# A change to a kernel

A Trainium2 kernel in raw Bass. Each change is traced through the code before it is run; then its result is given, and at the end why.

## The inputs

From the reference program:

~~~python
D_MODEL = 1024
BATCH = 1
SEQ = 2048
DEPTH = 1
CONV_WIDTH = D_MODEL
CONV_K = 3
MLA_HEADS = 8
QK_NOPE = 128
QK_ROPE = 64
V_HEAD = 128
Q_LORA = 384
KV_LORA = 256
MLA_WIDTH = MLA_HEADS * V_HEAD
ROPE_THETA = 10000.0
Q_BLOCK = 128
EPS = 1e-6
_SEGMENTS = [CONV_WIDTH, CONV_WIDTH, CONV_WIDTH, CONV_WIDTH,
             Q_LORA, KV_LORA, QK_ROPE, MLA_WIDTH,
             D_MODEL, D_MODEL]
N_IN = int(sum(_SEGMENTS))
SPLIT_POINTS = [int(v) for v in np.cumsum(_SEGMENTS)[:-1]]
kernel_name = "hybrid_conv_mla_gated_merge"
_drawn_inputs = setup_inputs
def setup_inputs(seed: int = 0) -> dict:
    key = jax.random.key(seed)
    ks = jax.random.split(key, 20)
    f32 = jnp.float32
    def w(k, shape, fan_in):
        return jax.random.normal(k, shape, f32) * (fan_in ** -0.5)
    def gain(k, shape):
        return 1.0 + 0.01 * jax.random.normal(k, shape, f32)
    x = jax.random.normal(ks[0], (BATCH, SEQ, D_MODEL), f32)
    c = jax.random.normal(ks[1], (BATCH, D_MODEL), f32)
    positions = jnp.broadcast_to(jnp.arange(SEQ, dtype=jnp.int32)[None, :], (BATCH, SEQ))
    return {
        "x": x,
        "c": c,
        "positions": positions,
        "w_ada": w(ks[2], (DEPTH, D_MODEL, 3 * D_MODEL), D_MODEL) * 0.1,
        "b_ada": 0.01 * jax.random.normal(ks[3], (DEPTH, 3 * D_MODEL), f32),
        "g_pre": gain(ks[4], (DEPTH, D_MODEL)),
        "w_in": w(ks[5], (DEPTH, D_MODEL, N_IN), D_MODEL),
        "conv_w": w(ks[6], (DEPTH, CONV_K, CONV_WIDTH), CONV_K),
        "w_conv_out": w(ks[7], (DEPTH, CONV_WIDTH, D_MODEL), CONV_WIDTH),
        "g_q": gain(ks[8], (DEPTH, Q_LORA)),
        "w_uq": w(ks[9], (DEPTH, Q_LORA, MLA_HEADS * (QK_NOPE + QK_ROPE)), Q_LORA),
        "g_kv": gain(ks[10], (DEPTH, KV_LORA)),
        "w_ukv": w(ks[11], (DEPTH, KV_LORA, MLA_HEADS * (QK_NOPE + V_HEAD)), KV_LORA),
        "w_mla_out": w(ks[12], (DEPTH, MLA_WIDTH, D_MODEL), MLA_WIDTH),
        "w_out": w(ks[13], (DEPTH, D_MODEL, D_MODEL), D_MODEL),
        "g_post": gain(ks[14], (DEPTH, D_MODEL)),
    }
def setup_inputs(seed=0):
    import zlib
    import numpy as np
    out = dict(_drawn_inputs(seed))
    spreads = {}
    factors = {'b_ada': 5.474,
     'g_pre': 8.0,
     'g_q': 22.993,
     'w_uq': 6.15,
     'g_kv': 24.445,
     'w_ukv': 3.416,
     'w_mla_out': 3.444,
     'g_post': 64.0}
    for name, (base, spread) in spreads.items():
        noise = np.random.default_rng([zlib.crc32(name.encode()), seed]).standard_normal(out[name].shape)
        drawn = base * np.exp(spread * noise) if base else spread * noise
        out[name] = __import__('jax').numpy.asarray(drawn.astype(out[name].dtype))
    for name, factor in factors.items():
        out[name] = (out[name] * factor).astype(out[name].dtype)
    return out
~~~

## The kernel

This version passes the check below. Parts that the changes do not touch are left out, as marked.

~~~python
from contextlib import ExitStack
import numpy as np
import concourse.bass as bass
from concourse import mybir
P = 128
SEQ, D = 2048, 1024
KD = D // P
CH = 512
NCH = SEQ // CH
SB = SEQ // P
HEADS, NOPE, ROPE, VD = 8, 128, 64, 128
Q_LORA, KV_LORA = 384, 256
KQ, KKV = Q_LORA // P, KV_LORA // P
# ... lines 14 to 16 left out
SCALE = float((NOPE + ROPE) ** -0.5)
HALF = ROPE // 2
MASKED = -3.0e38
N_LAT = 6
N_CONV = 4 * KD
N_GATES = 3 * KD
N_PROJ = N_LAT + N_CONV + N_GATES
T_ADA = N_PROJ
T_QR = T_ADA + KD
T_V = T_QR + HEADS // 2
T_K = T_V + KKV
T_Q = T_K + HEADS
T_MERGE = T_Q + HEADS
PER_CHUNK = 3 * KD
RAW = 4
# ... lines 32 to 57 left out
def chunk(s):
    return slice(s * CH, (s + 1) * CH)
# ... lines 60 to 65 left out
PT = 3
def head_plan(last):
    plan, waiting, done = [], [], [0] * 4
    after_turn = []
# ... lines 70 to 86 left out
    def row(nxt, r):
# ... lines 88 to 93 left out
        after_turn[:0] = late
    def flush():
        while after_turn:
            plan.extend(after_turn.pop(0))
    for g in range(4):
        nxt = g == 3
        if g == 0:
# ... lines 101 to 107 stand in the diff
        steps(g, SPREAD[g][0])
        for i in range(4):
            r = i if nxt else 4 * (g + 1) + i
            if not (nxt and last):
                row(nxt, r)
                if r == 15 and not last:
                    after_turn += [[("fetch", "k", 0)], [("fetch", "q", 0), ("fetch", "r", 0)]]
# ... lines 115 to 122 left out
def width_of(t):
    if T_QR <= t < T_V or T_Q <= t < T_MERGE:
        return KQ * P
    if T_K <= t < T_Q:
        return KKV * P
    return 1024
# ... lines 129 to 143 left out
WA_LOADS = ((0, 1), (1, 2), (2, 4), (4, 6), (6, 8))
U_SSQ = N_LAT
U_CONV = U_SSQ + 2
U_GATES = U_CONV + N_CONV
N_UNITS = U_GATES + N_GATES
M0 = N_LAT + N_GATES
G_QR, G_V = 0, HEADS // 2
G_K = G_V + SB // 2
G_Q = G_K + HEADS
G_UNITS = G_Q + HEADS
def build(nc, x, xt, cst, pos, b_gate, g_post, wada, w1, wqr, wv, wk, wq, wm, out):
    with ExitStack() as ctx:
        sem = lambda name: ctx.enter_context(nc.semaphore(name))
        sems = lambda name, n: [sem(f"{name}{i}") for i in range(n)]
        dram = lambda name, shape: nc.dram_tensor(name, shape, F32)
        psum = ctx.enter_context(nc.psum_tensor("psum", [P, 8, CH], F32))
        base = (nc.sbuf_base + 63) // 64 * 64
        def at(name, kib, shape, dt=F32):
            return nc.alloc_sbuf_tensor_at(name, [P] + list(shape), dt, offset=base + int(kib * 1024))
        w_raw = at("w_raw", 0, [RAW, 1024])
        w_hi = at("w_hi", 16, [2, 1024], F32R)
        w_lo = at("w_lo", 24, [2, 1024], F32R)
# ... lines 166 to 182 left out
        R = 34.5
# ... lines 184 to 189 left out
        stage = at("stage", R + 144, [2, SEQ])
# ... lines 191 to 199 left out
        masked = at("masked", R + 164, [2, CH])
        ang = at("ang", R + 144, [CH])
        pos_i = at("pos_i", R + 146, [CH], I32)
        turns = at("turns", R + 148, [CH])
        s_half = at("s_half", R + 150, [CH])
        tab = at("tab", R + 152, [3, CH])
        qn_hi = at("qn_hi", R, [KQ, SEQ], F32R)
# ... lines 207 to 217 stand in the diff
        rope_b = at("rope_b", R + 88, [SEQ])
        cos_t = at("cos_t", R + 124, [SEQ])
        sin_t = at("sin_t", R + 132, [SEQ])
        q_hi = at("q_hi", R, [SEQ], F32R)
        q_lo = at("q_lo", R + 8, [SEQ], F32R)
        v_hi = at("v_hi", R + 16, [SEQ], F32R)
        v_lo = at("v_lo", R + 24, [SEQ], F32R)
        sz = at("sz", R + 44, [2, CH])
        k_hi = at("k_hi", R + 48, [SEQ], F32R)
        k_lo = at("k_lo", R + 56, [SEQ], F32R)
        qr_s = at("qr_s", R + 64, [SEQ], F32R)
        kr_hi = at("kr_hi", R + 96, [SEQ], F32R)
        kr_lo = at("kr_lo", R + 104, [SEQ], F32R)
        a_raw = [at(f"a_raw{i}", R + (80, 88, 112)[i], [SEQ]) for i in range(3)]
# ... lines 232 to 247 left out
        sq_t = at("sq_t", R + 160, [2, CH])
        lat_d = dram("lat_d", (N_LAT, P, SEQ))
        r_d = dram("r_d", (2, SEQ))
        tab_d = dram("tab_d", (3, P, CH))
        y_d = dram("y_d", (KD, P, SEQ))
        gate_d = dram("gate_d", (N_GATES, P, SEQ))
        qr_d = dram("qr_d", (HEADS // 2, P, SEQ))
# ... lines 255 to 261 stand in the diff
        settled = sem("settled")
        x_in = sems("x_in", KD)
        wa_in = sems("wa_in", len(WA_LOADS))
        ready = sem("ready")
# ... lines 266 to 286 left out
        w_in = sems("w_in", RAW)
        whi = sem("whi")
        wlo = sem("wlo")
        p_full = sem("p_full")
        p_free = sems("p_free", 8)
        lat_sq = sem("lat_sq")
        lat_add = sem("lat_add")
        r_ready = sem("r_ready")
        r_out = sem("r_out")
        u_zero = sem("u_zero")
        cv_step = sem("cv_step")
# ... lines 298 to 311 stand in the diff
        nrm_lo = sem("nrm_lo")
        nrm_lo_g = sem("nrm_lo_g")
        ct_in = sem("ct_in")
        ra_in = sem("ra_in")
        rp_step = sem("rp_step")
        rp_out = sem("rp_out")
        a_in = sems("a_in", 3)
        kr_hi_r = sem("kr_hi_r")
        kr_lo_r = sem("kr_lo_r")
        fk_hi = sem("fk_hi")
        fk_lo = sem("fk_lo")
        fq_hi = sem("fq_hi")
        fq_lo = sem("fq_lo")
        fr_hi = sem("fr_hi")
        fr_lo = sem("fr_lo")
        fv_hi = sem("fv_hi")
        fv_lo = sem("fv_lo")
        s_full = sem("s_full")
        s_free = sems("s_free", NCH)
# ... lines 331 to 336 left out
        t_free = sems("t_free", PT)
        pt_hi_r = sem("pt_hi_r")
        pv_done = sem("pv_done")
        sz_in = sems("sz_in", 2)
        o_ready = sem("o_ready")
        o_out = sems("o_out", 2)
# ... lines 343 to 352 left out
        x_t_in = sems("x_t_in", 2)
# ... lines 354 to 357 left out
        out_done = sems("out_done", 2)
# ... lines 359 to 369 left out
        def _(sp):
            def settle():
                sp.sem_inc(settled, 1)
            def load_w(t, src, width, before):
                if before is not None:
                    sp.wait_ge(wlo, before)
                sp.dma_start(w_raw[:, t % RAW, 0:width], src).then_inc(w_in[t % RAW], 16)
            def load_tile(t):
                if t < T_QR:
                    src = w1[t]
                elif t < T_V:
                    src = wqr[t - T_QR]
                elif t < T_K:
                    src = wv[t - T_V]
                elif t < T_Q:
                    src = wk[t - T_K]
                elif t < T_MERGE:
# ... lines 387 to 392 stand in the diff
                sp.dma_start(pos_i[c * HALF:(c + 1) * HALF, :],
                             pos[:, chunk(c)].to_broadcast([HALF, CH])).then_inc(pos_in, 16)
            def load_wa(n):
                ks = slice(*WA_LOADS[n])
                sp.dma_start(wa[:, ks, :], wada[ks].rearrange("k p n -> p k n")).then_inc(wa_in[n], 16)
# ... lines 398 to 401 left out
            for n in range(2, len(WA_LOADS)):
                load_wa(n)
            for t in range(RAW):
# ... lines 405 to 423 stand in the diff
            with sp.Fori(0, KD) as i:
                for j in range(4):
                    t = N_LAT + j + RAW
                    load_w(t, w1[4 * i + t], 1024, 4 * i + (t - RAW + 1))
                sp.wait_ge(y_ready, 4 * i + 8)
                sp.dma_start(y_d[i], cv[:]).then_inc(y_out, 16)
            with sp.Fori(0, N_GATES // 4) as i:
# ... lines 431 to 456 stand in the diff
                    return tab_d[a].rearrange("(c f) t -> f c t", c=NCH)
                sp.dma_start(cos_t[rows, :].rearrange("p (c t) -> p c t", c=NCH), turned(0)).then_inc(ct_in, 16)
                sp.dma_start(sin_t[rows, :].rearrange("p (c t) -> p c t", c=NCH),
                             turned(2 if j % 2 == 0 else 1)).then_inc(ct_in, 16)
            def rope_load(n):
                src = lat_d[N_LAT - 1] if n == 0 else qr_d[n - 1]
                if n == 0:
                    sp.wait_ge(nrm_hi, (KQ + KKV) * NCH)
# ... lines 465 to 472 stand in the diff
                    sp.dma_start(rope_b[HALF * j:HALF * (j + 1), :],
# ... lines 474 to 480 stand in the diff
                elif g == G_V:
                    load_tile(T_V + RAW)
                    load_tile(T_V + 1 + RAW)
                elif g >= G_K:
                    load_tile(T_K + g - G_K + RAW)
                if g < G_V:
                    dst = qr_d[g]
                elif g < G_K:
                    b = 2 * (g - G_V)
                    dst = v_d[b:b + 2].rearrange("b p n -> p b n")
                elif g < G_Q:
# ... lines 492 to 534 stand in the diff
                if not last:
                    sp.wait_ge(fq_lo, NCH * h + NCH)
                    settle()
                    load_q(h + 1)
                    sp.wait_ge(fr_lo, NCH * h + NCH)
                    settle()
                    load_qr(pair, half)
                    sp.wait_ge(fv_lo, NCH * h + NCH)
                    load_k(h + 1)
                for g in range(4):
                    if g == 3 and not last:
                        sp.wait_ge(fk_lo, NCH * h + 2 * NCH)
                        settle()
                        load_v(h + 1)
                    if g == 2 and last:
                        sp.wait_ge(s_full, N_STEPS * HEADS)
                        for k in range(KD):
                            load_e(y_d, k, chunk(0))
                        sp.wait_ge(fr_lo, NCH * HEADS)
                        for n in range(4):
                            sp.dma_start(gr[:, n, :], gate_d[KD + n, :, chunk(0)]).then_inc(gr_in[n], 16)
                    sp.wait_ge(o_ready, 4 * h + (g + 2))
                    sp.dma_start(o_d[h, :, chunk(g)], sz[:, g % 2, :]).then_inc(o_out[g % 2], 16)
# ... lines 558 to 625 left out
        def _(pool):
            for b in range(8):
                pool.sem_inc(p_free[b], 1)
                pool.sem_inc(e_free[b], 1)
            for b in range(6):
                pool.sem_inc(g_free[b], 1)
# ... lines 632 to 657 left out
            for k in range(KD):
                ins = pool.tensor_scalar(c_b[:, k, :], ones[:], consts[:, C_C + k:C_C + k + 1], 1.0, ALU.mult,
                                         ALU.mult)
# ... lines 661 to 666 stand in the diff
                pool.wait_ge(r_x_ready, s + 1)
                for k in H_LO_POOL:
                    pool.tensor_tensor(x_raw[:, k, chunk(s)], x_raw[:, k, chunk(s)], r_x[:, chunk(s)],
                                       ALU.mult).then_inc(xr_g, 1)
            for t in range(2):
                w_low(t, 1024, t + 1)
            for s in range(NCH):
                for k in H_LO_POOL:
                    pool.wait_ge(hhi_ready, KD * s + k + 1)
                    pool.tensor_tensor(h_lo[:, k, chunk(s)], x_raw[:, k, chunk(s)],
                                       h_hi[:, k, chunk(s)].bitcast(F32), ALU.subtract).then_inc(hlo_g, 1)
            for t in range(2, RAW):
                w_low(t, 1024, t + 1)
            with pool.Fori(0, (N_PROJ + 2 - RAW) // 4) as i:
                for j in range(4):
                    w_low(RAW + j, 1024, 4 * i + (RAW + j + 1))
            for t in range(N_PROJ + 2, T_QR + 2):
# ... lines 684 to 702 stand in the diff
                pool.wait_ge(hi_r, NCH * h + (c + 1))
                pool.tensor_tensor(lo[:, chunk(c)], a_raw[slot][:, chunk(c)],
                                   hi[:, chunk(c)].bitcast(F32), ALU.subtract).then_inc(lo_r, 1)
            def normalise(h, r):
                pool.wait_ge(iv_ready, SB * h + (r + 1))
# ... lines 708 to 710 left out
            def block_low(first, k, hi, lo):
                pool.wait_ge(e_hi, first + k + 1)
                pool.tensor_tensor(lo[:, k, :], e_raw[:, k, :], hi[:, k, :].bitcast(F32),
                                   ALU.subtract).then_inc(e_lo, 1)
            def head(h, last):
                for item in head_plan(last):
                    if item[0] == "inv":
# ... lines 718 to 729 stand in the diff
            head(HEADS - 1, True)
            def merge(c, last):
                def low(j):
                    t = T_MERGE + 2 + j
                    if not (last and j + 2 >= PER_CHUNK):
                        w_low(t, 1024, PER_CHUNK * c + (t + 1))
# ... lines 736 to 744 left out
            for s in range(2):
                pool.wait_ge(o_out[s], 32 * HEADS)
# ... lines 747 to 750 left out
        def _(act):
            def w_high(t, width, n=None):
                act.wait_ge(w_in[t % RAW], 16 * (t // RAW + 1) if n is None else n)
                act.activation(w_hi[:, t % 2, 0:width], w_raw[:, t % RAW, 0:width], ACT.Copy).then_inc(whi, 1)
            for k in range(KD):
                act.wait_ge(x_in[k], 16)
                for f in range(2):
                    n = 2 * k + f
                    half = slice(1024 * f, 1024 * (f + 1))
# ... lines 760 to 764 left out
            act.activation(t2[:, 0:SB], t1[:, 0:SB], ACT.Sqrt).then_inc(rs_root, 1)
            for s in range(NCH):
                act.wait_ge(r_bc, s + 1)
                act.activation(r_x[:, chunk(s)], psum[:, s, :], ACT.Copy).then_inc(r_x_ready, 1)
# ... lines 769 to 774 left out
            for s in range(NCH):
                for k in range(KD):
                    act.wait_ge(h32_ready, KD * s + k + 1)
                    act.activation(h_hi[:, k, chunk(s)], x_raw[:, k, chunk(s)], ACT.Copy).then_inc(hhi_ready, 1)
            act.wait_ge(tab_out, 16)
            for t in range(N_LAT):
                for s in range(NCH):
# ... lines 782 to 788 stand in the diff
            act.wait_ge(rs, 6)
            act.activation(lat_root, lat_ms, ACT.Sqrt).then_inc(rs_root, 1)
            with act.Fori(0, KD) as i:
                for j in range(4):
                    unit = U_CONV + j
                    if j == 0:
                        for s in range(NCH):
                            act.wait_ge(p_full, 16 * i + (4 * unit + s + 1))
                            act.wait_ge(y_ready, 4 * i + (s + 1))
                            act.activation(vs[:, chunk(s)], psum[:, s, :], ACT.Copy).then_inc(p_free[s], 1)
                    if j == 3:
                        for s in range(NCH):
                            act.wait_ge(p_full, 16 * i + (4 * unit + s + 1))
                            act.wait_ge(p_free[4 + s], 2 * i + (unit // 2 + 1))
                            act.activation(vs[:, chunk(s)], psum[:, 4 + s, :], ACT.Sigmoid).then_inc(sg_ready, 1)
                    t = N_LAT + j + 2
                    act.wait_ge(p_full, 16 * i + 4 * (unit + 1))
                    w_high(t, 1024, 16 * i + 16 * (t // RAW + 1))
            def gates(i, m0, silu):
                for j in range(4):
                    unit = U_GATES + m0 + j
# ... lines 810 to 816 stand in the diff
                    act.wait_ge(p_full, 16 * i + 4 * (unit + 1))
                    w_high(t, 1024, 16 * i + 16 * (t // RAW + 1))
            with act.Fori(0, KD // 4) as i:
# ... lines 820 to 822 left out
            for t in range(N_PROJ + 2, T_QR + 2):
                act.wait_ge(g_gate, t - T_ADA - 1)
                w_high(t, width_of(t))
# ... lines 826 to 860 stand in the diff
                    act.wait_ge(nm_ready, SB * h + (r + 1))
                    act.wait_ge(t_full,
                                N_STEPS * h + (STEP0[3], N_STEPS, N_STEPS + STEP0[1], N_STEPS + STEP0[2])[g])
                for c in chunks:
                    w = score_width(r, c)
                    bank = score_bank(r, c)
                    act.activation(prob(r)[:, c * CH:c * CH + w], psum[:, bank, 0:w], ACT.Exp,
                                   bias=neg_max[:, r % 2, :], scale=SCALE,
                                   accum_out=row_sum[:, r % 2, c:c + 1]).then_inc(s_free[bank], 1)
            def turned(h, g, j, k):
# ... lines 871 to 873 left out
                act.activation(pt_hi[:, k % PT, cols], psum[:, 4 + k % PT, cols], ACT.Copy).then_inc(pt_hi_r, 1)
            def block_high(first, k, hi, loaded):
                act.wait_ge(x_in[k], loaded)
                act.activation(hi[:, k, :], e_raw[:, k, :], ACT.Copy).then_inc(e_hi, 1)
            def head(h, last):
                for item in head_plan(last):
                    if item[0] == "row":
                        exponentials(h + 1 if item[1] else h, item[2], range(min(2, item[2] // 4 + 1)))
                    elif item[0] == "exp":
                        exponentials(h + 1 if item[1] else h, item[2], [item[3]])
                    elif item[0] == "fetch":
                        if item[1:] == ("k", 0):
# ... lines 886 to 892 stand in the diff
                        else:
# ... lines 894 to 904 stand in the diff
            def merge(c, last):
                def high(j):
                    if last and j + 2 >= PER_CHUNK:
# ... lines 908 to 929 left out
                for n in range(KD):
                    high(KD + n)
                    act.wait_ge(m_r, KD * c + (n + 1))
                    act.activation(m_hi[:, n, :], m_a[:, n, :], ACT.Copy).then_inc(m_hi_r, 1)
# ... lines 934 to 947 left out
        def _(dve):
# ... lines 949 to 966 left out
            for k in range(1, KD):
                for f in range(2):
                    half = slice(1024 * f, 1024 * (f + 1))
# ... lines 970 to 1039 left out
            for t in range(KQ + KKV):
                dst = vs if t < KQ else cv
# ... lines 1042 to 1073 left out
            with dve.Fori(0, KD) as i:
# ... lines 1075 to 1093 left out
                for s in range(NCH):
                    dve.wait_ge(p_full, 16 * i + (4 * (U_CONV + 2) + s + 1))
                    dve.tensor_tensor(cv[:, chunk(s)], psum[:, s, :], cv[:, chunk(s)],
                                      ALU.mult).then_inc(p_free[s], 1)
                for s in range(NCH):
                    dve.wait_ge(sg_ready, 4 * i + (s + 1))
                    dve.tensor_tensor(vs[:, chunk(s)], psum[:, 4 + s, :], vs[:, chunk(s)],
                                      ALU.mult).then_inc(p_free[4 + s], 1)
                for s in range(NCH):
                    dve.wait_ge(p_free[4 + s], 2 * i + (n + 1))
                    dve.wait_ge(p_free[s], 2 * i + (n + 1))
                    dve.tensor_tensor(cv[:, chunk(s)], vs[:, chunk(s)], cv[:, chunk(s)],
                                      ALU.mult).then_inc(y_ready, 1)
            with dve.Fori(0, KD // 4) as i:
                for j in range(4):
                    for s in range(NCH):
                        b = 4 * (j % 2) + s
                        dve.wait_ge(sg_ready, 16 * i + (4 * KD + 4 * j + s + 1))
                        dve.tensor_tensor(stage[:, j % 2, chunk(s)], psum[:, b, :], stage[:, j % 2, chunk(s)],
                                          ALU.mult).then_inc(p_free[b], 1)
            dve.tensor_copy(c_hi[:], consts[:, C_C:C_C + KD]).then_inc(cb_step, 1)
            dve.wait_ge(cb_step, 2)
            dve.tensor_tensor(c_lo[:], consts[:, C_C:C_C + KD], c_hi[:].bitcast(F32),
                              ALU.subtract).then_inc(cb_step, 1)
            dve.wait_ge(cb_step, 3)
            for k in range(KD):
                dve.tensor_scalar(c_b_hi[:, k, :], ones[:], c_hi[:, k:k + 1].bitcast(F32), None,
# ... lines 1121 to 1131 stand in the diff
                for j, k in enumerate(ks):
# ... lines 1133 to 1139 stand in the diff
                lat_low(c, range(KQ), qn_hi, qn_lo, 0)
            dve.wait_ge(bg_in, 32)
            dve.wait_ge(g_gate, KD)
            for f in range(2):
                half = slice(f * CH, (f + 1) * CH)
                dve.tensor_tensor(gg[:, half], psum[:, 6 + f, :], bg[:, half], ALU.add).then_inc(g_free[6 + f], 1)
                dve.wait_ge(g_free[6 + f], 1)
                dve.tensor_tensor(gg[:, half], gg[:, half], gp[:, half], ALU.mult).then_inc(gg_step, 1)
# ... lines 1148 to 1151 left out
            for n in range(5):
                dve.wait_ge(ra_in, 80 * (n + 1))
                dve.tensor_tensor(rope_a[:], rope_a[:], cos_t[:], ALU.mult).then_inc(rp_step, 1)
                dve.tensor_tensor(rope_b[:], rope_b[:], sin_t[:], ALU.mult).then_inc(rp_step, 1)
                dve.wait_ge(rp_step, 3 * n + 2)
                dve.tensor_tensor(rope_a[:], rope_a[:], rope_b[:], ALU.add).then_inc(rp_step, 1)
            MX = N_STEPS + SB
            def rotary_low(h, c):
                dve.wait_ge(fr_hi, NCH * h + (c + 1))
                dve.tensor_tensor(qr_s[ROPE:P, chunk(c)], a_raw[2][ROPE:P, chunk(c)],
                                  qr_s[ROPE:P, chunk(c)].bitcast(F32), ALU.subtract).then_inc(fr_lo, 1)
# ... lines 1163 to 1212 left out
            def merge(c, last):
# ... lines 1214 to 1233 left out
                for b in range(4):
# ... lines 1235 to 1252 left out
                    for f in range(2):
                        half = slice(f * CH, (f + 1) * CH)
# ... lines 1255 to 1266 left out
        def _(pe):
# ... lines 1268 to 1295 left out
            def unit(p, kk, x_hi, x_lo, full, free, tile_n, free_n, before=None):
                pe.wait_ge(wlo, tile_n)
                for s in range(NCH):
                    pe.wait_ge(free[4 * p + s], free_n)
# ... lines 1300 to 1313 left out
            for n, src in enumerate((vs, cv)):
                for s in range(NCH):
                    pe.wait_ge(p_free[4 * n + s], U_SSQ // 2 + 1)
                    pe.wait_ge(lat_add, 4 * (KQ - 2) + s + 1 if n == 0 else 4 * (KQ - 1) + s + 1)
                    pe.matmul(psum[:, 4 * n + s, :], ones[:], src[:, chunk(s)], start=True,
                              stop=True).then_inc(p_full, 1)
            with pe.Fori(0, (N_CONV + N_GATES) // 4) as i:
                for j in range(4):
                    unit(j % 2, KD, h_hi, h_lo, p_full, p_free, 4 * i + (N_LAT + j + 1),
                         2 * i + (U_CONV // 2 + j // 2 + 1))
            for b in range(8):
                pe.wait_ge(p_free[b], N_UNITS // 2 + 1)
            pe.wait_ge(cb_step, 3 + 2 * KD)
# ... lines 1327 to 1332 stand in the diff
                                            w_lo[:, t % 2, chunk(f)]), start=k == 0, stop=k == KD - 1)
                last.then_inc(g_gate, 1)
            def qn_chunk(s, k):
                if k == KQ - 1:
                    pe.wait_ge(nrm_lo_g, s + 1)
                else:
                    pe.wait_ge(nrm_lo, (KQ - 1) * s + k + 1)
            for g in range(G_V):
                unit(g % 2, KQ, qn_hi, qn_lo, g_full, g_free, T_QR + g + 1, g // 2 + 1, qn_chunk if g == 0 else None)
            pe.wait_ge(wlo, T_V + KKV)
            for g in range(G_V, G_K):
                for s in range(NCH):
                    b, f = 2 * (g - G_V) + s // 2, s % 2
                    pe.wait_ge(nrm_lo, (KQ - 1) * NCH + (KKV - 1) * (b // 4 + 1))
                    pe.wait_ge(nrm_lo_g, NCH + b // 4 + 1)
                    bank = 4 * (g % 2) + s
                    pe.wait_ge(g_free[bank], g // 2 + 1)
                    pairs = []
                    for k in range(KKV):
                        pairs += parts(kn_hi[:, k, block(b)], kn_lo[:, k, block(b)],
                                       w_hi[:, k, chunk(f)], w_lo[:, k, chunk(f)])
                    accumulate(pe, psum[:, bank, :], pairs).then_inc(g_full, 1)
            for first, tile, kk, hi, lo in ((G_K, T_K, KKV, kn_hi, kn_lo), (G_Q, T_Q, KQ, qn_hi, qn_lo)):
# ... lines 1356 to 1362 stand in the diff
                nb = r // 4 + 1
                pe.wait_ge(fk_lo, NCH * h + nb)
                pe.wait_ge(fq_lo, NCH * h + nb)
                pe.wait_ge(fr_lo, NCH * h + nb)
                for c in range(nb):
# ... lines 1368 to 1378 left out
                    pe.matmul(bank, q_hi[:, rows], k_hi[:, cols], start=False, stop=True).then_inc(s_full, 1)
            def head(h, last):
                for item in head_plan(last):
                    if item[0] == "row":
                        scores(h + 1 if item[1] else h, item[2])
                    elif item[0] == "turn":
                        g, j, k = item[1:]
                        slot = k % PT
                        pe.wait_ge(t_free[slot], T_USES[slot] * h + (k // PT + 1))
                        for i in range(max(0, j - 4 * g), 4):
                            if j == 0:
                                pe.wait_ge(p_ready, SB * h + (4 * g + i + 3))
                            ins = pe.transpose(psum[:, 4 + slot, block(i)], prob(4 * g + i)[:, block(j)], ident[:])
                        ins.then_inc(t_full, 1)
                    elif item[0] == "mul":
                        g, j, k = item[1:]
                        slot = k % PT
# ... lines 1396 to 1398 left out
                        pe.wait_ge(t_free[slot], T_USES[slot] * h + (k // PT + 2))
                        cols = step_cols(g, j)
                        accumulate(pe, psum[:, 7, cols], parts(v_hi[:, block(j)], v_lo[:, block(j)],
                                                               pt_hi[:, slot, cols], pt_lo[:, slot, cols]),
# ... lines 1403 to 1408 stand in the diff
            for c in range(NCH):
                pe.wait_ge(s_free[c], BANK_USES * HEADS + 1)
            for s in range(PT):
                pe.wait_ge(t_free[s], T_USES[s] * HEADS + 1)
            pe.wait_ge(o_ready, 4 * HEADS + 1)
            def merge(c):
                for n in range(2 * KD):
                    hi, lo = (y_hi, y_lo) if n < KD else (o_hi, o_lo)
                    pe.wait_ge(wlo, PER_CHUNK * c + (T_MERGE + n + 1))
# ... lines 1418 to 1424 left out
                for k in range(KD):
                    pe.wait_ge(wlo, PER_CHUNK * c + (T_MERGE + 2 * KD + k + 1))
# ... lines 1427 to 1497 left out
~~~

## The check

Each version is built for the chip and then run in the instruction-level simulator with its race detector on. The run must end, and the outputs must be finite and agree with the reference within bounds. A version can fail by a data race, a semaphore race, a deadlock, NaN or inf, wrong values, a read of memory that it has not written, or a refusal by the build. The simulator fills memory that was never written with NaN and refuses most reads of bytes that still belong to an earlier tile. The race detector takes semaphore waits and drains, with what follows from them, as order. Queue order serves between TensorE's matmuls and transposes, except in the row-tile case below; on another engine it does not order a compute instruction's write after an earlier compute instruction's read, whatever the distance. It also counts as data races, when nothing orders them, two engines on one PSUM bank and 32-partition quadrant, reads included; two matmuls from different row tiles of one tiling mode into one bank and quadrant; and two Pool instructions in which different Q7 cores both read or both write the same 16 partitions, the cores being counted from each operand's start partition. A wait on an engine's compute instruction covers its earlier compute instructions. Most reads of SBUF or PSUM bytes last written under another tensor's name are refused, padding included.

## Change 1, to the kernel above

~~~diff
--- before.py
+++ after.py
@@ -101,7 +101,7 @@
             plan.append(("fetch", "v", 0))
             after_turn += [[("fetch", "v", c)] for c in range(1, NCH)]
         if g == 3 and last:
-            after_turn += [[("fetch", "y", k)] for k in range(KD)]
+            after_turn += [[("fetch", "y", k)] for k in range(KD)] + [[("fetch", "w", n)] for n in range(2)]
         if g == 3 and not last:
             after_turn += [[("fetch", what, c)] for what, c in
                            (("k", 1), ("k", 2), ("k", 3), ("q", 1), ("r", 1), ("q", 2), ("r", 2), ("q", 3), ("r", 3))]
@@ -207,11 +207,11 @@
         qn_lo = at("qn_lo", R + 24, [KQ, SEQ], F32R)
         kn_hi = at("kn_hi", R + 48, [KKV, SEQ], F32R)
         kn_lo = at("kn_lo", R + 64, [KKV, SEQ], F32R)
-        lat = at("lat", R + 80, [KQ + KKV, SEQ])
+        lat = [at(f"lat{k}", R + (136, 80, 88, 96, 104)[k], [SEQ]) for k in range(KQ + KKV)]
         c_b_hi = at("c_b_hi", R + 128, [KD, P], F32R)
         c_b_lo = at("c_b_lo", R + 132, [KD, P], F32R)
-        bg = at("bg", R + 136, [D])
-        gp = at("gp", R + 140, [D])
+        bg = at("bg", R + 112, [D])
+        gp = at("gp", R + 116, [D])
         gg = at("gg", R + 120, [D])
         r_lat = at("r_lat", R + 160, [SEQ])
         rope_a = at("rope_a", R + 80, [SEQ])
@@ -255,7 +255,7 @@
         v_d = dram("v_d", (SB, P, HEADS * VD))
         k_d = dram("k_d", (HEADS, P, SEQ))
         q_d = dram("q_d", (HEADS, P, SEQ))
-        roped_d = dram("roped_d", (1 + HEADS // 2, P, SEQ))
+        roped_d = dram("roped_d", (HEADS // 2, P, SEQ))
         o_d = dram("o_d", (HEADS, P, SEQ))
         cst_in = sem("cst_in")
         pos_in = sem("pos_in")
@@ -298,14 +298,15 @@
         sg_ready = sem("sg_ready")
         y_ready = sem("y_ready")
         y_out = sem("y_out")
-        st_out = sem("st_out")
+        st_out = sems("st_out", 2)
         cb_step = sem("cb_step")
         bg_in = sem("bg_in")
+        wlo_v = sem("wlo_v")
         g_gate = sem("g_gate")
         gg_step = sem("gg_step")
         g_full = sem("g_full")
         g_free = sems("g_free", 8)
-        lat_in = sems("lat_in", 2)
+        lat_in = sems("lat_in", 3)
         r_in = sem("r_in")
         nrm = sem("nrm")
         nrm_hi = sem("nrm_hi")
@@ -387,6 +388,8 @@
                     src = wq[t - T_Q]
                 else:
                     src = wm[t - T_MERGE]
+                if T_QR > t - RAW >= T_ADA:
+                    sp.wait_ge(wlo_v, t - RAW - T_ADA + 1)
                 load_w(t, src, width_of(t), t - RAW + 1 if t >= RAW else None)
             sp.dma_start(consts[:], cst).then_inc(cst_in, 16)
             for c in range(NCH):
@@ -405,19 +408,16 @@
                 load_tile(t)
             sp.wait_ge(tab_ready, 2)
             sp.dma_start(tab_d.ap().rearrange("a p n -> p a n"), tab[:]).then_inc(tab_out, 16)
-            def store(dst, m, free, at_least, dst_view=None):
-                if not (isinstance(m, int) and m == 0):
-                    sp.wait_ge(st_out, 16 * m)
-                    settle()
+            def store(dst, slot, free, at_least):
                 for s in range(NCH):
                     sp.wait_ge(free[s], at_least)
-                slot = m % 2 if isinstance(m, int) else dst_view
-                sp.dma_start(dst, stage[:, slot, :]).then_inc(st_out, 16)
+                    settle()
+                sp.dma_start(dst, stage[:, slot, :]).then_inc(st_out[slot], 16)
             def banks(sem_list, n):
                 return sem_list[4 * (n % 2):4 * (n % 2) + 4]
             for t in range(N_LAT):
                 load_tile(t + RAW)
-                store(lat_d[t], t, banks(p_free, t), t // 2 + 2)
+                store(lat_d[t], t % 2, banks(p_free, t), t // 2 + 2)
             sp.wait_ge(r_ready, 1)
             with nc.allow_non_contiguous_dma(reason="columns to rows, 16 KiB in all"):
                 sp.dma_start(r_d.ap().rearrange("n (b p) -> p (n b)", p=P), r_lat_col).then_inc(r_out, 16)
@@ -431,26 +431,33 @@
                 for j in range(4):
                     t = N_LAT + N_CONV + j + RAW
                     load_w(t, w1[4 * i + t], 1024, 4 * i + (t - RAW + 1))
-                    store(gate_d[4 * i + j], 4 * i + (N_LAT + j), banks(p_free, j),
-                          2 * i + (U_GATES // 2 + j // 2 + 2), dst_view=j % 2)
+                    store(gate_d[4 * i + j], j % 2, banks(p_free, j), 2 * i + (U_GATES // 2 + j // 2 + 2))
+            for n in range(2):
+                sp.wait_ge(st_out[n], 16 * (N_LAT // 2))
+            sp.wait_ge(r_out, 16)
             sp.wait_ge(y_out, 16 * KD + 16)
-            sp.dma_start(bg[:], b_gate.to_broadcast([P, D])).then_inc(bg_in, 16)
-            sp.dma_start(gp[:], g_post.to_broadcast([P, D])).then_inc(bg_in, 16)
+            sp.dma_start(r_lat[:], r_d[0:1].to_broadcast([P, SEQ])).then_inc(r_in, 16)
+            sp.dma_start(lat[0][:], lat_d[0]).then_inc(lat_in[0], 16)
             for t in range(T_ADA + RAW, T_ADA + RAW + 2):
                 load_tile(t)
             sp.wait_ge(p_full, 4 * N_UNITS)
-            sp.wait_ge(r_out, 16)
-            sp.wait_ge(st_out, 16 * M0)
-            sp.dma_start(r_lat[:], r_d[0:1].to_broadcast([P, SEQ])).then_inc(r_in, 16)
-            for n, ks in enumerate((slice(0, KQ), slice(KQ, KQ + KKV))):
-                sp.dma_start(lat[:, ks, :], lat_d[ks].rearrange("k p n -> p k n")).then_inc(lat_in[n], 16)
-            for t in range(T_ADA + RAW + 2, T_ADA + RAW + KD):
+            for k in (1, 2):
+                sp.dma_start(lat[k][:], lat_d[k]).then_inc(lat_in[k], 16)
+            for t in range(T_ADA + RAW + 2, T_ADA + RAW + 6):
+                load_tile(t)
+            sp.dma_start(bg[:], b_gate.to_broadcast([P, D])).then_inc(bg_in, 16)
+            sp.dma_start(gp[:], g_post.to_broadcast([P, D])).then_inc(bg_in, 16)
+            for k in range(KQ, KQ + KKV):
+                sp.wait_ge(nrm, 1)
+                sp.dma_start(lat[k][:], lat_d[k]).then_inc(lat_in[k - KQ], 16)
+            for t in range(T_ADA + RAW + 6, T_ADA + RAW + KD):
                 load_tile(t)
             sp.wait_ge(nrm, KQ * NCH)
             sp.dma_start(r_lat[:], r_d[1:2].to_broadcast([P, SEQ])).then_inc(r_in, 16)
             sp.wait_ge(tab_out, 16)
             sp.wait_ge(g_gate, KD)
             sp.wait_ge(gg_step, 2)
+            sp.wait_ge(nrm_lo, (KQ - 1) * NCH)
             for j in range(4):
                 rows = slice(HALF * j, HALF * (j + 1))
                 def turned(a):
@@ -465,8 +472,11 @@
                     sp.wait_ge(nrm_lo, (KQ + KKV - 2) * NCH)
                     sp.wait_ge(nrm_lo_g, 2 * NCH)
                 else:
-                    sp.wait_ge(st_out, 16 * (M0 + n))
-                    sp.wait_ge(rp_out, 16 * n)
+                    sp.wait_ge(st_out[(n - 1) % 2], 16 * ((M0 + n - 1) // 2 + 1))
+                    if n == 1:
+                        sp.wait_ge(kr_lo_r, NCH)
+                    else:
+                        sp.wait_ge(rp_out, 16 * (n - 1))
                 sp.dma_start(rope_a[:], src).then_inc(ra_in, 16)
                 for j in range(4):
                     o = j ^ 1
@@ -474,7 +484,20 @@
                                  src[HALF * o:HALF * (o + 1), :]).then_inc(ra_in, 16)
             def rope_store(n):
                 sp.wait_ge(rp_step, 3 * (n + 1))
-                sp.dma_start(roped_d[n], rope_a[:]).then_inc(rp_out, 16)
+                sp.dma_start(roped_d[n - 1], rope_a[:]).then_inc(rp_out, 16)
+            def load_k(h):
+                sp.dma_start(a_raw[0][:, :], k_d[h]).then_inc(a_in[0], 16)
+            def load_q(h):
+                sp.dma_start(a_raw[1][:, :], q_d[h]).then_inc(a_in[1], 16)
+            def load_qr(pair, half):
+                for d in range(2):
+                    sp.dma_start(a_raw[2][ROPE * d:ROPE * (d + 1), :],
+                                 roped_d[pair, ROPE * half:ROPE * (half + 1), :]).then_inc(a_in[2], 16)
+            def load_v(h):
+                sp.dma_start(a_raw[0][:, :].rearrange("p (b n) -> p b n", b=SB),
+                             v_d[:, :, bass.ds(h * VD, VD)].rearrange("b p n -> p b n")).then_inc(a_in[0], 16)
+            def load_sz(h, g):
+                sp.dma_start(sz[:, g % 2, :], gate_d[h, :, chunk(g)]).then_inc(sz_in[g % 2], 16)
             for g in range(G_UNITS):
                 if g < G_V:
                     load_tile(T_QR + g + RAW)
@@ -492,43 +515,32 @@
                     dst = k_d[g - G_K]
                 else:
                     dst = q_d[g - G_Q]
-                sp.wait_ge(st_out, 16 * (M0 + g))
                 for s in range(NCH):
                     sp.wait_ge(banks(g_free, g)[s], g // 2 + 2)
-                src = stage[:, (M0 + g) % 2, :]
+                src = stage[:, g % 2, :]
                 if G_V <= g < G_K:
                     src = src.rearrange("p (b n) -> p b n", b=2)
-                sp.dma_start(dst, src).then_inc(st_out, 16)
+                sp.dma_start(dst, src).then_inc(st_out[g % 2], 16)
                 n, part = (g - G_V - 1) // 3, (g - G_V - 1) % 3
                 if 0 <= n < 5 and part == 0:
                     rope_load(n)
-                if 0 <= n < 5 and part == 2:
+                if 1 <= n < 5 and part == 2:
                     rope_store(n)
-            sp.wait_ge(st_out, 16 * (M0 + G_UNITS))
-            sp.wait_ge(rp_out, 16 * 5)
+                if g == G_Q + 1:
+                    sp.wait_ge(rp_out, 16 * (HEADS // 2))
+                    sp.wait_ge(st_out[G_K % 2], 16 * ((M0 + G_K) // 2 + 1))
+                    load_k(0)
+                    load_qr(0, 0)
+                if g == G_Q + 2:
+                    sp.wait_ge(st_out[G_Q % 2], 16 * ((M0 + G_Q) // 2 + 1))
+                    load_q(0)
+            for n in range(2):
+                sp.wait_ge(st_out[n], 16 * ((M0 + G_UNITS) // 2))
+            sp.wait_ge(fk_lo, NCH)
+            load_v(0)
             sp.wait_ge(g_full, 4 * G_UNITS)
-            def load_k(h):
-                sp.dma_start(a_raw[0][:, :], k_d[h]).then_inc(a_in[0], 16)
-            def load_q(h):
-                sp.dma_start(a_raw[1][:, :], q_d[h]).then_inc(a_in[1], 16)
-            def load_qr(pair, half):
-                for d in range(2):
-                    sp.dma_start(a_raw[2][ROPE * d:ROPE * (d + 1), :],
-                                 roped_d[pair + 1, ROPE * half:ROPE * (half + 1), :]).then_inc(a_in[2], 16)
-            def load_v(h):
-                sp.dma_start(a_raw[0][:, :].rearrange("p (b n) -> p b n", b=SB),
-                             v_d[:, :, bass.ds(h * VD, VD)].rearrange("b p n -> p b n")).then_inc(a_in[0], 16)
-            def load_sz(h, g):
-                sp.dma_start(sz[:, g % 2, :], gate_d[h, :, chunk(g)]).then_inc(sz_in[g % 2], 16)
-            sp.dma_start(a_raw[0][:, :], roped_d[0]).then_inc(a_in[0], 16)
-            load_q(0)
-            load_qr(0, 0)
             load_sz(0, 0)
             load_sz(0, 1)
-            sp.wait_ge(kr_lo_r, NCH)
-            load_k(0)
-            sp.wait_ge(fk_lo, NCH)
-            load_v(0)
             def load_e(src, k, cols):
                 sp.dma_start(e_raw[:, k, :], src[k, :, cols]).then_inc(x_in[k], 16)
             def head(h, last, pair=None, half=None):
@@ -661,6 +673,8 @@
             ins.then_inc(cb_step, 1)
             def w_low(t, width, n):
                 pool.wait_ge(whi, n)
+                if T_ADA <= t < T_QR:
+                    width = CH
                 pool.tensor_tensor(w_lo[:, t % 2, 0:width], w_raw[:, t % RAW, 0:width],
                                    w_hi[:, t % 2, 0:width].bitcast(F32), ALU.subtract).then_inc(wlo, 1)
             for s in range(NCH):
@@ -684,19 +698,21 @@
                 w_low(t, width_of(t), t + 1)
             def lat_low(k, c, n, dst, j):
                 pool.wait_ge(nrm_hi, n)
-                pool.tensor_tensor(dst[0][:, j, chunk(c)], lat[:, k, chunk(c)],
+                pool.tensor_tensor(dst[0][:, j, chunk(c)], lat[k][:, chunk(c)],
                                    dst[1][:, j, chunk(c)].bitcast(F32), ALU.subtract).then_inc(nrm_lo_g, 1)
             for c in range(NCH):
                 lat_low(KQ - 1, c, KQ * (c + 1), (qn_lo, qn_hi), KQ - 1)
             w_low(T_QR + 2, width_of(T_QR + 2), T_QR + 3)
             for c in range(NCH):
                 lat_low(KQ + KKV - 1, c, KQ * NCH + KKV * (c + 1), (kn_lo, kn_hi), KKV - 1)
-            for t in range(T_QR + 3, T_MERGE + 2):
+            for t in range(T_QR + 3, T_K):
                 w_low(t, width_of(t), t + 1)
             for c in range(NCH):
                 pool.wait_ge(kr_hi_r, c + 1)
-                pool.tensor_tensor(kr_lo[:, chunk(c)], a_raw[0][:, chunk(c)],
+                pool.tensor_tensor(kr_lo[:, chunk(c)], rope_a[:, chunk(c)],
                                    kr_hi[:, chunk(c)].bitcast(F32), ALU.subtract).then_inc(kr_lo_r, 1)
+            for t in range(T_K, T_Q + HEADS - 1):
+                w_low(t, width_of(t), t + 1)
             def fetch(h, what, c):
                 hi, lo, slot, hi_r, lo_r = {"k": (k_hi, k_lo, 0, fk_hi, fk_lo), "q": (q_hi, q_lo, 1, fq_hi, fq_lo),
                                             "v": (v_hi, v_lo, 0, fv_hi, fv_lo)}[what]
@@ -718,12 +734,15 @@
                         normalise(h + 1 if item[1] else h, item[2])
                     elif item[0] == "fetch" and item[1] == "y":
                         block_low(0, item[2], y_hi, y_lo)
+                    elif item[0] == "fetch" and item[1] == "w":
+                        w_low(T_MERGE + item[2], 1024, T_MERGE + item[2] + 1)
                     elif item[0] == "fetch" and item[1] != "r":
                         fetch(h if item[1] == "v" else h + 1, item[1], item[2])
             for c in range(NCH):
                 fetch(0, "k", c)
-                fetch(0, "q", c)
+            w_low(T_MERGE - 1, width_of(T_MERGE - 1), T_MERGE)
             for r in range(4):
+                fetch(0, "q", r)
                 normalise(0, r)
             with pool.Fori(0, HEADS - 1) as h:
                 head(h, False)
@@ -782,7 +801,7 @@
                     b = 4 * (t % 2) + s
                     act.wait_ge(p_full, 4 * t + s + 1)
                     if t >= 2:
-                        act.wait_ge(st_out, 16 * (t - 1))
+                        act.wait_ge(st_out[t % 2], 16 * (t // 2))
                         act.wait_ge(lat_sq, 4 * (t - 2) + s + 1)
                     act.activation(stage[:, t % 2, chunk(s)], psum[:, b, :], ACT.Copy).then_inc(p_free[b], 1)
                 w_high(t + 2, 1024)
@@ -810,7 +829,7 @@
                     for s in range(NCH):
                         b = 4 * (j % 2) + s
                         act.wait_ge(p_full, 16 * i + (4 * unit + s + 1))
-                        act.wait_ge(st_out, 64 * i + 16 * (N_LAT + m0 + j - 1))
+                        act.wait_ge(st_out[j % 2], 32 * i + 16 * ((N_LAT + m0 + j) // 2))
                         act.activation(stage[:, j % 2, chunk(s)], psum[:, b, :], ACT.Sigmoid)\
                            .then_inc(sg_ready if silu else p_free[b], 1)
                     t = N_LAT + N_CONV + m0 + j + 2
@@ -826,35 +845,41 @@
             def lat_high(c, ks, dst, base):
                 for j, k in enumerate(ks):
                     act.wait_ge(nrm, base + len(ks) * c + j + 1)
-                    act.activation(dst[:, j, chunk(c)], lat[:, k, chunk(c)], ACT.Copy).then_inc(nrm_hi, 1)
+                    act.activation(dst[:, j, chunk(c)], lat[k][:, chunk(c)], ACT.Copy).then_inc(nrm_hi, 1)
             for c in range(NCH):
                 lat_high(c, range(KQ), qn_hi, 0)
+            def fetch(h, what, c):
+                dst, slot, loaded, hi_r = {"k": (k_hi, 0, 32 * h + 16, fk_hi), "q": (q_hi, 1, 16 * h + 16, fq_hi),
+                                           "r": (qr_s, 2, 32 * h + 32, fr_hi), "v": (v_hi, 0, 32 * h + 32, fv_hi)}[what]
+                act.wait_ge(a_in[slot], loaded)
+                act.activation(dst[:, chunk(c)], a_raw[slot][:, chunk(c)], ACT.Copy).then_inc(hi_r, 1)
             for g in range(G_UNITS):
                 for s in range(NCH):
                     b = 4 * (g % 2) + s
                     act.wait_ge(g_full, 4 * g + s + 1)
-                    act.wait_ge(st_out, 16 * (M0 + g - 1))
-                    act.activation(stage[:, (M0 + g) % 2, chunk(s)], psum[:, b, :], ACT.Copy).then_inc(g_free[b], 1)
+                    if g == G_K - 1 and s == NCH - 1:
+                        w_high(T_K, width_of(T_K))
+                        w_high(T_K + 1, width_of(T_K + 1))
+                    act.wait_ge(st_out[g % 2], 16 * ((M0 + g) // 2))
+                    act.activation(stage[:, g % 2, chunk(s)], psum[:, b, :], ACT.Copy).then_inc(g_free[b], 1)
                 if g < G_V:
                     w_high(T_QR + g + 2, width_of(T_QR + g + 2))
-                elif g == G_K - 1:
-                    act.wait_ge(g_full, 4 * G_K)
-                    w_high(T_K, width_of(T_K))
-                    w_high(T_K + 1, width_of(T_K + 1))
-                elif g >= G_K:
+                elif G_K <= g < G_UNITS - 2:
                     t = T_K + g - G_K + 2
                     w_high(t, width_of(t))
                 if g == 0:
                     for c in range(NCH):
                         lat_high(c, range(KQ, KQ + KKV), kn_hi, KQ * NCH)
-            act.wait_ge(a_in[0], 16)
-            for c in range(NCH):
-                act.activation(kr_hi[:, chunk(c)], a_raw[0][:, chunk(c)], ACT.Copy).then_inc(kr_hi_r, 1)
-            def fetch(h, what, c):
-                dst, slot, loaded, hi_r = {"k": (k_hi, 0, 32 * h + 32, fk_hi), "q": (q_hi, 1, 16 * h + 16, fq_hi),
-                                           "r": (qr_s, 2, 32 * h + 32, fr_hi), "v": (v_hi, 0, 32 * h + 48, fv_hi)}[what]
-                act.wait_ge(a_in[slot], loaded)
-                act.activation(dst[:, chunk(c)], a_raw[slot][:, chunk(c)], ACT.Copy).then_inc(hi_r, 1)
+                if g == G_V + 3:
+                    act.wait_ge(rp_step, 3)
+                    for c in range(NCH):
+                        act.activation(kr_hi[:, chunk(c)], rope_a[:, chunk(c)], ACT.Copy).then_inc(kr_hi_r, 1)
+                if g == G_Q + 4:
+                    for c in range(NCH):
+                        fetch(0, "k", c)
+                if g == G_Q + 5:
+                    for c in range(NCH):
+                        fetch(0, "r", c)
             def exponentials(h, r, chunks):
                 g = r // 4
                 if 0 in chunks:
@@ -886,7 +911,9 @@
                             act.wait_ge(s_full, N_STEPS * h + N_STEPS)
                         if item[1:] == ("v", 0):
                             act.wait_ge(pv_done, N_STEPS * h + 1)
-                        if item[1] == "y":
+                        if item[1] == "w":
+                            w_high(T_MERGE + item[2], 1024)
+                        elif item[1] == "y":
                             if item[2] == 0:
                                 act.wait_ge(s_full, N_STEPS * HEADS)
                             block_high(0, item[2], y_hi, 32)
@@ -894,11 +921,12 @@
                             fetch(h if item[1] == "v" else h + 1, item[1], item[2])
                     elif item[0] == "turn":
                         turned(h, *item[1:])
-            for c in range(NCH):
-                for what in "kqr":
-                    fetch(0, what, c)
+            act.wait_ge(rp_step, 15)
             for r in range(4):
+                fetch(0, "q", r)
                 exponentials(0, r, [0])
+            for n in range(2):
+                act.wait_ge(st_out[n], 16 * ((M0 + G_UNITS) // 2))
             with act.Fori(0, HEADS - 1) as h:
                 head(h, False)
             head(HEADS - 1, True)
@@ -1121,11 +1149,16 @@
                                   ALU.mult).then_inc(cb_step, 1)
                 dve.tensor_scalar(c_b_lo[:, k, :], ones[:], c_lo[:, k:k + 1], None,
                                   ALU.mult).then_inc(cb_step, 1)
+            for k in range(KD):
+                t = T_ADA + k
+                dve.wait_ge(whi, t + 1)
+                dve.tensor_tensor(w_lo[:, t % 2, chunk(1)], w_raw[:, t % RAW, chunk(1)],
+                                  w_hi[:, t % 2, chunk(1)].bitcast(F32), ALU.subtract).then_inc(wlo_v, 1)
             def lat_norm(c, ks, r_n, g0):
                 dve.wait_ge(r_in, r_n)
                 for k in ks:
-                    dve.wait_ge(lat_in[k // KQ], 16)
-                    dve.scalar_tensor_tensor(out=lat[:, k, chunk(c)], in0=lat[:, k, chunk(c)],
+                    dve.wait_ge(lat_in[k % KQ], 16 * (k // KQ + 1))
+                    dve.scalar_tensor_tensor(out=lat[k][:, chunk(c)], in0=lat[k][:, chunk(c)],
                                              scalar=consts[:, g0 + k:g0 + k + 1], in1=r_lat[:, chunk(c)],
                                              op0=ALU.mult, op1=ALU.mult).then_inc(nrm, 1)
             def lat_low(c, ks, hi, lo, base):
@@ -1133,7 +1166,7 @@
                     if j == len(ks) - 1:
                         continue
                     dve.wait_ge(nrm_hi, base + len(ks) * c + j + 1)
-                    dve.tensor_tensor(lo[:, j, chunk(c)], lat[:, k, chunk(c)], hi[:, j, chunk(c)].bitcast(F32),
+                    dve.tensor_tensor(lo[:, j, chunk(c)], lat[k][:, chunk(c)], hi[:, j, chunk(c)].bitcast(F32),
                                       ALU.subtract).then_inc(nrm_lo, 1)
             for c in range(NCH):
                 lat_norm(c, range(KQ), 16, C_GQ)
@@ -1327,6 +1360,7 @@
             for k in range(KD):
                 t = T_ADA + k
                 pe.wait_ge(wlo, t + 1)
+                pe.wait_ge(wlo_v, k + 1)
                 for f in range(2):
                     last = accumulate(pe, psum[:, 6 + f, :],
                                       parts(c_b_hi[:, k, :], c_b_lo[:, k, :], w_hi[:, t % 2, chunk(f)],
@@ -1356,7 +1390,7 @@
                 with pe.Fori(0, HEADS // 2) as i:
                     for j in range(2):
                         unit(j, kk, hi, lo, g_full, g_free, 2 * i + (tile + j + 1), i + (first // 2 + 1))
-            for b in range(8):
+            for b in range(4):
                 pe.wait_ge(g_free[b], G_UNITS // 2 + 1)
             pe.wait_ge(kr_lo_r, NCH)
             def scores(h, r):
@@ -1403,6 +1437,8 @@
                                    start=j == 0, stop=j == STEPS[g] - 1).then_inc(pv_done, 1)
             for r in range(4):
                 scores(0, r)
+            for b in range(4, 8):
+                pe.wait_ge(g_free[b], G_UNITS // 2 + 1)
             with pe.Fori(0, HEADS - 1) as h:
                 head(h, False)
             head(HEADS - 1, True)
~~~

### Trace

1. Hunks in order.
- `head_plan`: two `("fetch","w",n)` items join the last head.
- `lat` becomes five tensors: lat0 at R+136, lat1 to lat4 at R+80 to R+112. `bg` and `gp` move to R+112 and R+116.
- `roped_d` drops to four tiles.
- `st_out` becomes two semaphores, `lat_in` three, and `wlo_v` is new.
- `load_tile` gains a `wlo_v` wait; `store` loses its `st_out` wait and settles after each `free` wait.
- SP reorders the latent, `bg`, `gp` and adaLN weight loads. The rotated key (`rope_load(0)`'s tile) is no longer stored in `roped_d`; `load_k(0)`, `load_qr(0, 0)` and `load_q(0)` move into the G loop.
- Pool: `w_low` narrows to `CH` for `T_ADA <= t < T_QR`; kr_lo reads `rope_a`; the `w_low` ranges are split.
- ACT: `st_out` counts per slot; kr_hi and the first fetches sit inside the G loop; two merge tiles move into the last head.
- DVE: a new loop writes `w_lo[:, t % 2, chunk(1)]` for eight tiles.
- PE: it also waits on `wlo_v`, and the `g_free` wait is split into banks 0-3 and 4-7.

2. Constants: N_PROJ = 6+32+24 = 62, so T_ADA = 62, T_QR = 70, T_V = 74, T_K = 76, T_Q = 84, T_MERGE = 92, M0 = 30, G_V = 4, G_K = 12, G_Q = 20, G_UNITS = 28.

3. Do the `st_out` counts hold per slot? Latents put 3 stores in each slot. The first gate waits 16*(6//2) = 48, and `32*i` follows two stores per slot per trip. For g = 0 the wait is 16*15 = 240 after 3+12 stores; g = 27 waits 16*28. The final SP wait is 16*29 = 15+14 stores. A store follows ACT's `p_free` or `g_free` increments, which follow ACT's wait for the slot's earlier store. Only one store per slot is therefore in flight, and the full count is meaningful.

4. Does lat0 (R+136 to R+144) clash with `sin_t` (R+132 to R+140)? The `sin_t` load sits behind `sp.wait_ge(nrm_lo, (KQ - 1) * NCH)` = 8, which covers DVE's low parts of lat0 and, through `nrm_hi`, ACT's reads. `r_lat` waits on `r_out` and on both `st_out` at 48. The other owners of R+136 before this point are in lines left out.

5. `rope_a` as the kr source: ACT waits `rp_step` 3, after the first rotated sum. `rope_load(1)` waits `kr_lo_r` NCH, which follows `kr_hi_r`, so both readers precede the reload. kr_hi and kr_lo overwrite lat3 and lat4; `rope_load(0)` waited `nrm_lo` 12 and `nrm_lo_g` 8, closing that.

6. Moved fetches: `load_k(0)` at g = 21 overwrites `rope_a` after `rp_out` 64, and k_d[0] is stored by then (16*22 = 15+7 stores in slot 0). `load_q(0)` waits 16*26 = 15+11 stores. k_hi replaces kn_hi at ACT's g = 24, whose `g_full` wait is past the last K unit. q_hi replaces qn_hi after `g_full` 112. These are ordered.

7. Could the new waits deadlock? SP's load of tile 95 at g = 27 needs `wlo` 92. Pool does tile 91 after fetching k, whose `fk_hi` ACT gives at g = 24, fed by SP at g = 21. ACT makes high tile 91 at g = 25. The `nrm` wait in SP follows loads 68 to 71; DVE needs only up to tile 69 to reach `lat_norm`. No cycle appears.

8. Now the split of the adaLN low half. DVE runs
`for k in range(KD): t = T_ADA + k`, waits `whi` at t+1, and writes `w_lo[:, t % 2, chunk(1)]`. The tiles are 62 to 69. Does Pool leave that half alone for all eight? The narrowing tests the Python argument `t`. Pool's last peeled loop is `for t in range(N_PROJ + 2, T_QR + 2)`, that is 64 to 71, so tiles 64 to 69 get width 512.

9. Tiles 62 and 63 come from `with pool.Fori(0, (N_PROJ + 2 - RAW) // 4) as i`, 15 trips. The call is `w_low(RAW + j, 1024, 4 * i + (RAW + j + 1))`. In the first trip tiles 4 to 7 are done; in a middle trip, i = 7, tiles 32 to 35; in the last, i = 14, tiles 60 to 63. The argument `t` is always 4, 5, 6 or 7, so `T_ADA <= t` is false and the width stays 1024. For i = 14, j = 2 Pool waits `whi` 63 and writes all 1024 columns of `w_lo[:, 0]`; for j = 3 it waits `whi` 64 and writes `w_lo[:, 1]`.

10. Is anything between those writes and DVE's? For k = 0 DVE waits `whi` 63 and writes columns 512 to 1023 of `w_lo[:, 0]`; for k = 1 it waits `whi` 64 and writes the same half of `w_lo[:, 1]`. Both engines are released by the same ACT increment. Before it, ACT's wait on `p_full` reaches only the units of tiles 60 and 61, hence `wlo` 61 and 62, not Pool's tile 62 (`wlo` 63) or tile 63 (`wlo` 64). DVE's other preceding waits are on `cb_step` and `sg_ready`; Pool's `cb_step` increment is issued long before these tiles. DVE waits on no `wlo`, and Pool waits on no `wlo_v`. The Trainium skill (architecture page) states that engines run in parallel and synchronize only through semaphores. Two writes to the same bytes are therefore unordered, though their values agree.

11. Does PE's later double wait help? `pe.wait_ge(wlo, t + 1)` and `pe.wait_ge(wlo_v, k + 1)` order the reads after both writes, but not one write against the other. For tile 64, ACT's `g_gate` 1 wait puts the next writers behind both, so the overlap is confined to tiles 62 and 63.

12. Remaining places: merge tiles 92 and 93 are converted once, by `w_high` and `w_low` under the "w" items, and merge starts at T_MERGE + 2. Score rows 0 to 3 before the `g_free` 4-7 wait depend on `score_bank` and `prob`, whose lines are left out. Nothing there is taken as a fault.

13. Weighing: the values would be right, since both engines compute the same difference, and no hang was found. The certain fault is the unordered write by Pool and DVE to the upper half of `w_lo` for tiles 62 and 63, present on every schedule. The forecast is a data race reported there.

Verdict before the run: it fails with a data race (chance of passing: 4 in 100).

### Result

The version failed with a data race.

~~~text
RaceCondition: Single-core race (core 0)
WRITE(w_lo_51) without proper synchronization with prior op WRITE(w_lo_51) which is DVE instruction #403, but this WRITE is only synchronized with DVE instructions through #384.
Prior Instruction I-4718 : DVE TensorTensor wait:S[whi]>=63 out=[dt.float32r@w_lo_51_set+512:[[2048, 128], [1, 512]]] in=[dt.float32@w_raw_49_set+2560:[[4096, 128], [1, 512]], dt.float32@w_hi_50_set+512:[[2048, 128], [1, 512]]] op=AluOpType.subtract  update:S[wlo_v]++1
Current Instruction I-1519 :  PL TensorTensor wait:S[whi]>=R[Pool_tmp_1516] out=[dt.float32r@w_lo_51_set:[[2048, 128], [1, 1024]]] in=[dt.float32@w_raw_49_set+2048:[[4096, 128], [1, 1024]], dt.float32@w_hi_50_set:[[2048, 128], [1, 1024]]] op=AluOpType.subtract  update:S[wlo]++1
~~~

## Trying a fix

Step 9 found this fault: the message's DVE #403 waits `whi` 63 and writes `w_lo` from column 512, while Pool's I-1519, with its register wait, writes all 1024. Peeling the last `pool.Fori` trip gives tiles 62 and 63 their true `t`. Separately, SP's `nrm` 1 does not cover DVE's wait for lat1 on `lat_in[1]`, which lat4's load also raises.

~~~diff
--- before.py
+++ after.py
@@ -449,5 +449,5 @@
             sp.dma_start(gp[:], g_post.to_broadcast([P, D])).then_inc(bg_in, 16)
             for k in range(KQ, KQ + KKV):
-                sp.wait_ge(nrm, 1)
+                sp.wait_ge(nrm, k - KQ + 1)
                 sp.dma_start(lat[k][:], lat_d[k]).then_inc(lat_in[k - KQ], 16)
             for t in range(T_ADA + RAW + 6, T_ADA + RAW + KD):
@@ -692,8 +692,8 @@
             for t in range(2, RAW):
                 w_low(t, 1024, t + 1)
-            with pool.Fori(0, (N_PROJ + 2 - RAW) // 4) as i:
+            with pool.Fori(0, (N_PROJ + 2 - RAW) // 4 - 1) as i:
                 for j in range(4):
                     w_low(RAW + j, 1024, 4 * i + (RAW + j + 1))
-            for t in range(N_PROJ + 2, T_QR + 2):
+            for t in range(N_PROJ - 2, T_QR + 2):
                 w_low(t, width_of(t), t + 1)
             def lat_low(k, c, n, dst, j):
~~~

Fourteen trips cover tiles 4 to 59 and the peeled loop covers 60 to 71, so `wlo` still rises once per tile and tiles 62 to 69 get `CH` columns from Pool. The second `nrm` wait becomes 2, reached once lat1 is normalised, and its inputs are already issued, so no cycle arises. The main risk is a hidden fault at the moved addresses or early fetches, some of whose neighbours are left out. Chance of passing: 80 in 100.

The patched version passed the check.

The pass confirms the cure of the reported race; the patched version was not run on a chip. The split stays on all eight tiles; four tiles leave the hardware loop. `k - KQ + 1` was not tested alone, and no run reported a fault at `lat_in[1]`. By the printed lines, of DVE's `lat_in` waits `nrm` 1 covers only lat0's; the hunk makes SP wait behind the one for lat1 too. `nrm` 2 comes with lat1's first chunk, not with all of lat1; that is enough, since DVE's first wait for lat1 has then passed.

## Why change 1 failed

The deciding rule is the message's own: a write needs synchronization with the earlier write, and a shared releasing increment gives none. Before the change, by the printed lines, Pool alone wrote `w_lo`, in its own order, so there was no second writer.

On a chip (not run) both engines subtract the same operands, and PE and the `w_raw` reload wait for both, so wrong values look unlikely. The Trainium skill (architecture page) calls unsynced concurrent access a hazard.

The trace in hindsight. The forecast was right, and steps 9 and 10 decided it. Step 3 has one false phrase, "A store follows ACT's `p_free` or `g_free` increments": for the silu gates ACT increments `sg_ready`, and DVE's multiply into `stage` gives `p_free`. The counts there recompute correctly (48, 240, 16*28, 16*29), and the ordering conclusion stands. Step 10's "DVE waits on no `wlo`" rests partly on left-out DVE lines; the message settles the doubt for this pair. Step 10's list of DVE's other preceding waits, `cb_step` and `sg_ready`, is too short: the printed convolution loop also waits on `p_full` and `p_free`, but only for earlier units, so the conclusion stands. Step 7 checks the `nrm` wait for deadlock, but no step asks whether it keeps lat4's `lat_in[1]` increments clear of DVE's wait for lat1. Steps 4 and 12 say that they rest on left-out lines; the patched version's pass settles them for the simulator. Tile 63 is not named by the message.

To carry over. When part of a tile's work moves to another engine behind a Python test on the tile index, check which call sites pass the real index: a call inside a hardware loop whose index argument leaves out the loop value, as `RAW + j` does, passes only the first trip's value, so the old engine may still write the part that moved.
